# A change to a kernel

A Trainium2 kernel in raw Bass. Each change is traced through the code before it is run; then its result is given, and at the end why.

## The inputs

From the reference program:

~~~python
D_MODEL = 1024
BATCH = 1
SEQ = 512
DEPTH = 1
CHUNK = 64
MEM_LEN = 256
EPS = 1e-6
S5_WIDTH = D_MODEL // 2
S5_GROUP_DIM = 16
S5_GROUPS = S5_WIDTH // S5_GROUP_DIM
S5_STATE = 64
SGU_WIDTH = D_MODEL // 2
SGU_GROUPS = 4
SGU_GROUP_DIM = SGU_WIDTH // SGU_GROUPS
SGU_BLOCK = 2 * CHUNK
XA_HEADS = 4
XA_HEAD_DIM = 128
XA_WIDTH = XA_HEADS * XA_HEAD_DIM
N_BRANCHES = 3
D_FF = -(-8 * D_MODEL // (3 * 256)) * 256
SPLITS = (S5_WIDTH, S5_WIDTH + SGU_WIDTH, S5_WIDTH + 2 * SGU_WIDTH,
          S5_WIDTH + 2 * SGU_WIDTH + XA_WIDTH)
IN_WIDTH = S5_WIDTH + 2 * SGU_WIDTH + XA_WIDTH + N_BRANCHES * D_MODEL
kernel_name = "hybrid_s5_gmlp_memxattn_block"
~~~

The reference program's inputs, by name, type and shape:

~~~text
x: float32 [1, 512, 1024]
mem: float32 [1, 256, 1024]
g_mix: float32 [1, 1024]
w_in: float32 [1, 1024, 5120]
b_gate: float32 [1, 3072]
a_re: float32 [1, 32, 64]
a_im: float32 [1, 32, 64]
log_dt: float32 [1, 32]
bm_re: float32 [1, 32, 64, 16]
bm_im: float32 [1, 32, 64, 16]
cm_re: float32 [1, 32, 16, 64]
cm_im: float32 [1, 32, 16, 64]
d_skip: float32 [1, 512]
w_glu: float32 [1, 512, 512]
b_glu: float32 [1, 512]
g_sgu: float32 [1, 512]
beta_sgu: float32 [1, 512]
w_s: float32 [1, 4, 128, 128]
b_s: float32 [1, 4, 128]
g_mem: float32 [1, 1024]
w_kv: float32 [1, 1024, 1024]
w_a_out: float32 [1, 512, 1024]
w_b_out: float32 [1, 512, 1024]
w_c_out: float32 [1, 512, 1024]
w_out: float32 [1, 1024, 1024]
g_ffn: float32 [1, 1024]
w_gate: float32 [1, 1024, 2816]
w_up: float32 [1, 1024, 2816]
w_down: float32 [1, 2816, 1024]
g_final: float32 [1024]
~~~

## The kernel

This version passes the check below. Parts that the changes do not touch are left out, as marked.

~~~python
from contextlib import ExitStack
import concourse.bass as bass
import numpy as np
from concourse import mybir
P = 128
D = 1024
T = 512
M = 256
KD = D // P
WB = 512
KB = WB // P
FF = 2816
KF = FF // P
HALF = T // 2
HEADS = 4
EPS = 1e-6
SCALE = 128.0 ** -0.5
TILE = 1024
BLOCKS = 16
ROUND = 4
ROUNDS = BLOCKS // ROUND
L = 4
NC = T // L
CH = 32
T_ZA, T_ZV = 0, 4
T_QK = 8
T_VU = 16
T_J1 = 24
T_J2 = T_J1 + 6 * 4
T_GLU = T_J2 + 4
T_WO = T_J2 + 14
T_FF = T_WO + KD
T_DN = T_FF + 4 * (KF // 2)
TILES = T_DN + KF
PAIRS = KF // 2
GROUPS = ((0, 2), (2, 5), (5, 8), (8, 11))
UNITS = PAIRS + 2 * len(GROUPS)
# ... lines 38 to 43 stand in the diff
C_ID = C_BGLU + 4
C_ARE = C_ID + P
C_AIM, C_LDT = C_ARE + 16, C_ARE + 32
C_BRE = C_ARE + 48
C_BIM = C_BRE + 256
C_CRE = C_BIM + 256
C_CIM = C_CRE + 256
C_D = C_CIM + 256
N_SMALL = C_D + 16
TWO_PI = 2 * np.pi
ROUNDER = 12582912.0
PI_HI = 6.28125
PI_MID = float(np.float32(round((TWO_PI - PI_HI) * 2 ** 20) / 2 ** 20))
PI_LO = float(np.float32(TWO_PI - PI_HI - PI_MID))
HALF_PI = float(np.float32(np.pi / 2))
SIN_MAX = 3.1415925
def build(nc, xt_d, xtok_d, mem_d, mtok_d, small_d, sgu_d, row_d, w_d, mix_d, half_d, out_d):
    F = mybir.dt.float32
    R = mybir.dt.float32r
    ACT = mybir.ActivationFunctionType
    ALU = mybir.AluOpType
    AX = mybir.AxisListType.X
    ds = bass.ds
    with ExitStack() as ctx:
        def sem(name):
            return ctx.enter_context(nc.semaphore(name))
        base = (nc.sbuf_base + 63) // 64 * 64
        def at(name, off, shape, dt=F):
            return nc.alloc_sbuf_tensor_at(name, shape, dt, offset=off)
        o_raw = base
        o_hi = o_raw + RAW * 4096
        o_lo = o_hi + NS * 4096
        o_x = o_lo + NS * 4096
        o_h = o_x + 16384
        o_a = o_h + 32768
        o_b = o_a + 16384
        o_c = o_b + 32768
        o_u = o_c + 32768
        o_e = o_u + 8192
        o_f = o_e + 16384
        o_g = o_f + 8192
        o_uc = o_g + 6144
        o_s = o_uc + 8192
# ... lines 87 to 105 left out
        UNIT_SLOT = (0, 1, 2, 3, 4, 5, 6, 0, 1, 2, 6)
        UNIT_DVE = (6, 8)
        UNIT_POOL = tuple(k for k in range(PAIRS) if k not in UNIT_DVE)
        s1 = at("s1", o_raw, [P, 2, WB])
        s5 = at("s5", o_raw + 4096, [P, 2, WB])
        u2 = at("u2", o_hi, [P, 2, WB])
        u3 = at("u3", o_s + (4 * C_BRE + 63) // 64 * 64, [P, 2, WB])
# ... lines 113 to 115 left out
        raw3 = [at(f"raw3_{i}", o, [P, 3, WB]) for i, o in enumerate((o_h, o_h + 6144, o_h + 24576))]
        hi3 = [at(f"hi3_{i}", o, [P, 3, WB], R) for i, o in enumerate((o_h + 12288, o_e))]
        lo3 = [at(f"lo3_{i}", o, [P, 3, WB], R) for i, o in enumerate((o_h + 18432, o_e + 6144))]
# ... lines 119 to 121 left out
        vM = at("vM", o_a + 12288, [P, 2, WB])
        mgf = at("mgf", o_a, [P, KD, T])
        vtok = at("vtok", o_b, [P, 4, WB])
        mtok = at("mtok", o_b, [P, 2, D])
        ug = at("ug", o_b + 8192, [P, KB, T])
        sgu = at("sgu", o_b + 16384, [P, 4, WB])
        prob = at("prob", o_b + 24576, [P, 8, M])
        bb_tmp = at("bb_tmp", o_b + 24576, [P, 4, BLOCKS, 16])
        ba = [at(f"ba{i}", o_b + 2048 * i, [P, ROUND, L, CH]) for i in range(2)]
        gt = [at(f"gt{i}", o_b + 4096 + 2048 * i, [P, ROUND, P]) for i in range(2)]
        ca = [[at(f"ca{j}_{i}", o + 2560 * i, [P, ROUND, L + 1, CH]) for i in range(2)]
              for j, o in enumerate((o_b + 8192, o_u))]
        toep = at("toep", o_b + 16384, [P, ROUND, P])
        rot = [at(f"rot{i}", o_b + 20480 + 2048 * i, [P, ROUND, NC]) for i in range(4)]
        st = [at(f"st{i}", o_b + 28672 + 2048 * i, [P, ROUND, NC]) for i in range(2)]
        ya_hi = at("ya_hi", o_b, [P, KB, T], R)
        ya_lo = at("ya_lo", o_b + 8192, [P, KB, T], R)
        y2f = at("y2f", o_b + 16384, [P, 2, T])
        mg_hi = at("mg_hi", o_b, [P, KD, T], R)
        mg_lo = at("mg_lo", o_b + 16384, [P, KD, T], R)
        m_hi = at("m_hi", o_c, [P, KD, M], R)
        m_lo = at("m_lo", o_c + 8192, [P, KD, M], R)
        yb_hi = at("yb_hi", o_c, [P, KB, T], R)
        yb_lo = at("yb_lo", o_c + 8192, [P, KB, T], R)
        y2_hi = at("y2_hi", o_c, [P, KB, T], R)
        y2_lo = at("y2_lo", o_c + 8192, [P, KB, T], R)
        tab_tmp = at("tab_tmp", o_c + 16384, [P, 4, BLOCKS, NC // 2])
        pow_tmp = at("pow_tmp", o_c + 16384, [P, 4, 2, BLOCKS, 16])
        o_hiT = at("o_hiT", o_c + 16384, [P, HEADS, T], R)
        o_loT = at("o_loT", o_c + 24576, [P, HEADS, T], R)
        uT = at("uT", o_u, [P, KB, T])
        ops = at("ops", o_a, [P, 4, 2, PAIRS, HALF], R)
        op4 = at("op4", o_f, [P, 2, PAIRS, HALF], R)
        second = at("second", o_a + 2 * PAIRS * HALF * 4, [P, PAIRS, T])
        second_lo = at("second_lo", o_a + 2 * PAIRS * HALF * 4, [P, PAIRS, T], R)
        second_hi = at("second_hi", o_a, [P, PAIRS, T], R)
        assert o_a + 8 * PAIRS * HALF * 4 == o_e and o_f + 2 * PAIRS * HALF * 4 == o_s
        xtok = at("xtok", o_b + 8192, [P, 4, D])
        cosT = at("cosT", o_e, [P, BLOCKS, NC])
        sinT = at("sinT", o_e + 8192, [P, BLOCKS, NC])
        odd = at("odd", o_e, [P, T])
# ... lines 163 to 168 stand in the diff
        mrstd = at("mrstd", o_f + 1024, [P, M])
        pT = at("pT", o_f, [P, 2, 2, T])
        yaf = at("yaf", o_f, [P, KB, T])
        mf = at("mf", o_f, [P, 2, T])
        sq = at("sq", o_g, [P, 2, T])
        sqsum = at("sqsum", o_g + 4096, [P, T])
        th = at("th", o_g, [P, 2, T])
        prod = at("prod", o_g + 4096, [P, T])
        xdiag = at("xdiag", o_g, [P, 4, P])
        mdiag = at("mdiag", o_g + 2048, [P, 2, P])
        uc = at("uc", o_uc, [P, BLOCKS, NC])
        small = at("small", o_s, [P, N_SMALL])
        s5p = at("s5p", o_d, [P, 20, BLOCKS])
        o_d2 = o_d + 1280
        ones = at("ones", o_d2, [P, P])
        rstd = at("rstd", o_d2 + 512, [P, T])
        o_d3 = o_d2 + 2560
        (eps, hbias, tstd, trstd, mtstd, mtrstd, tssq) = (
            at(n, o_d3 + 128 * i, shape) for i, (n, shape) in enumerate((
                ("eps", [P, 1]), ("hbias", [P, 28]), ("tstd", [P, 4]), ("trstd", [P, 4]),
                ("mtstd", [P, 2]), ("mtrstd", [P, 2]), ("tssq", [P, 6]))))
        assert o_d3 + 128 * 7 <= nc.sbuf_usable_end, o_d3 + 128 * 7 - nc.sbuf_usable_end
        (stats, mv, vrs, vstd, smx, snm, ssum, srec) = (
            at(n, o_s + (4 * C_BRE + 63) // 64 * 64 + 128 * i, shape) for i, (n, shape) in enumerate((
                ("stats", [P, 4, 6]), ("mv", [P, 4, 2]), ("vrs", [P, 4]), ("vstd", [P, 4]),
                ("smx", [P, 16]), ("snm", [P, 16]), ("ssum", [P, 16]), ("srec", [P, 16]))))
        bank = [ctx.enter_context(nc.psum_tensor(f"bank{i}", [P, T], F)) for i in range(8)]
        ident = small[:, C_ID:C_ID + P]
        def fv(t):
            return t.bitcast(F)
        def flat(ap):
            return ap.rearrange("p a b -> p (a b)")
        def sems(names):
            return [sem(n) for n in names.split()]
        raw_loaded = [sem(f"raw_loaded{i}") for i in range(RAW)]
        first_loaded = [sem(f"first_loaded{i}") for i in range(4)]
        w_rounded, w_ready, w_half, first_rounded = sems("w_rounded w_ready w_half first_rounded")
        w_used = sem("w_used")
        X_PARTS = ((0, 1), (1, 2), (2, 3), (3, 4), (4, 6), (6, 8))
        x_loaded = [sem(f"x_loaded{i}") for i in range(len(X_PARTS))]
        vec_loaded, small_loaded, mem_loaded, sgu_loaded = sems(
            "vec_loaded small_loaded mem_loaded sgu_loaded")
        xtok_loaded = [sem(f"xtok_loaded{i}") for i in range(4)]
        mtok_loaded = sem("mtok_loaded")
        consts, wst_masked, hbias_ready, tables_ready = sems("consts wst_masked hbias_ready tables_ready")
        dve_step = sem("dve_step")
        NORM_KEYS = {"x": ("hi", "lo"), "m": ("hi", "lo"), "f": ("sq", "sum", "ssq", "std", "hi", "lo")}
        norms = {n: dict(zip(keys, sems(" ".join(f"{n}_{k}" for k in keys)))) for n, keys in NORM_KEYS.items()}
        tok_sq, tok_std, diag_x, diag_m, wide_x, wide_m, rstd_ready, mrstd_ready = sems(
            "tok_sq tok_std diag_x diag_m wide_x wide_m rstd_ready mrstd_ready")
        za_taken, zv_taken, zq_taken, k_taken, v_taken, zu_scaled, zu_ready = sems(
            "za_taken zv_taken zq_taken k_taken v_taken zu_scaled zu_ready")
        var_ready, vstd_ready, vln_ready = sems("var_ready vstd_ready vln_ready")
        sgu_done, sgu_taken, yb_f, yb_hi_s, yb_lo_s = sems("sgu_done sgu_taken yb_f yb_hi_s yb_lo_s")
        sc_done, mx_ready, exp_done, srec_ready, p_ready = sems("sc_done mx_ready exp_done srec_ready p_ready")
        pt_done, pt_act, pt_dve, pv_done, o_hi_s, o_lo_s = sems("pt_done pt_act pt_dve pv_done o_hi_s o_lo_s")
        dt_ready, ang_ready, trig_ready = sems("dt_ready ang_ready trig_ready")
        j1_g, j1_th, j1_merge = sems("j1_g j1_th j1_merge")
        uc_ready, pow_ready, pads_ready, ca0_ready, ba_ready, ca_ready = sems(
            "uc_ready pow_ready pads_ready ca0_ready ba_ready ca_ready")
        gt_done, gt_ready, toep_ready, vin_done, st_ready, y_done, y_taken = sems(
            "gt_done gt_ready toep_ready vin_done st_ready y_done y_taken")
        ya_hi_s, ya_lo_s, glu_th, y2_f, y2_hi_s, y2_lo_s = sems("ya_hi_s ya_lo_s glu_th y2_f y2_hi_s y2_lo_s")
        j2_g, j2_th, j2_prod, j2_m, j2_hi, j2_lo = sems("j2_g j2_th j2_prod j2_m j2_hi j2_lo")
        x1_ready = sem("x1_ready")
        ff_g, ff_u, ff_silu, ff_act, ff_sum, ff_hi, ff_lo = sems("ff_g ff_u ff_silu ff_act ff_sum ff_hi ff_lo")
        mix_loaded, mixed, mix_stored, half_stored = sems("mix_loaded mixed mix_stored half_stored")
        unit_loaded = [sem(f"unit_loaded{i}") for i in range(7)]
        unit_half, unit_dve, p5_done, s1_ready, s5_ready = sems("unit_half unit_dve p5_done s1_ready s5_ready")
        load3 = [sem(f"load3_{i}") for i in range(3)]
        rounded3, ready3, used3 = sems("rounded3 ready3 used3")
        half_loaded = [sem(f"half_loaded{i}") for i in range(len(GROUPS))]
        half_hi, half_lo, sums_ready, p2_done, c_ready = sems("half_hi half_lo sums_ready p2_done c_ready")
        x1_turned, dn_done, o_sq, o_bias, o_std, o_rec, x2g_ready = sems(
            "x1_turned dn_done o_sq o_bias o_std o_rec x2g_ready")
        row_loaded, out_dve, out_act, out_stored = sems("row_loaded out_dve out_act out_stored")
        def before(eng, *sems):
            for x in sems:
                eng.drain().then_inc(x, 1)
        SCORE_BANK, PT_BANK = (0, 2, 0, 0), (2, 2, 0, 2)
        SGU_BANK = (6, 7, 0, 1)
        J2_TILE = [T_J2 + t for t in (0, 1, 2, 3, 6, 7, 10, 11)]
        J2_OUT = [T_J2 + t for t in (8, 9, 12, 13)]
        Y_BANK, G_BANK = (2, 3, 6, 7), (0, 1, 4, 5)
        OUT_BANK = ((0, 2), (1, 3), (4, 6), (5, 7))
        OUT_ORDER = (2, 3, 0, 1)
        def pieces(u):
            return 3 if u < PAIRS else GROUPS[(u - PAIRS) % 4][1] - GROUPS[(u - PAIRS) % 4][0]
        def loads(u):
            return 3 if u < PAIRS else 1 if u >= PAIRS + 4 else pieces(u)
        def loaded3(u):
            return 16 * sum(loads(x) for x in range(u % 3, u + 1, 3))
        class Steps:
            def __init__(self, eng, s):
                self.eng, self.s, self.base, self.n = eng, s, 0, 0
            def go(self, ins):
                ins.then_inc(self.s, 1)
                self.n += 1
            def wait(self):
                self.eng.wait_ge(self.s, self.base + self.n)
            def link(self, ins):
                self.go(ins)
                self.wait()
            def enter(self, i, per):
                self.outer, self.per = self.base + self.n, per
                self.base, self.n = self.base + self.n + i * per, 0
            def leave(self, count):
                assert self.n == self.per, self.n
                self.base, self.n = self.outer + count * self.per, 0
        block = ctx.enter_context(nc.Block())
        @block.sync
        def _(sp):
            def load_weights(s, t, tile):
                sp.dma_start(raw[:, s, :], tile).then_inc(raw_loaded[s], 16)
            def load_x(i):
                k0, k1 = X_PARTS[i]
                sp.dma_start(xT[:, k0:k1, :], xt_d[:, k0:k1, :]).then_inc(x_loaded[i], 16)
            def load_first(t, j):
                c = slice(j * TILE // 2, (j + 1) * TILE // 2)
                sp.dma_start(raw[:, t, c], w_d[t, :, c]).then_inc(first_loaded[2 * t + j], 16)
            def next_weights(t):
                sp.wait_ge(w_ready, t + 1 - RAW)
                load_weights(t % RAW, t, w_d[t, :, :])
            sp.dma_start(small[:, 0:C_BRE], small_d[:, 0:C_BRE]).then_inc(vec_loaded, 16)
            for k in range(4):
                load_first(k // 2, k % 2)
                load_x(k)
            load_x(4)
            next_weights(2)
            load_x(5)
            next_weights(3)
            for t in range(4):
                sp.dma_start(xtok[:, t, :], xtok_d[:, t, :]).then_inc(xtok_loaded[t], 16)
            next_weights(4)
            sp.dma_start(memf[:, :, :], mem_d).then_inc(mem_loaded, 16)
            sp.dma_start(small[:, C_BRE:N_SMALL], small_d[:, C_BRE:N_SMALL]).then_inc(small_loaded, 16)
            sp.dma_start(mtok[:, :, :], mtok_d).then_inc(mtok_loaded, 16)
            for t in range(5, 8):
# ... lines 307 to 340 stand in the diff
                    eng.wait_ge(unit_dve, UNIT_DVE.index(k) + 1)
                else:
                    eng.wait_ge(w_ready, T_DN + UNIT_POOL.index(k) + 1)
            def load_unit(k):
                if k < 2:
                    sp.wait_ge(w_ready, T_DN - 1 + k)
                elif 3 <= k < 6:
                    sp.wait_ge(w_used, T_DN)
                elif k == 6:
                    sp.wait_ge(mix_stored, 16 * PAIRS)
                elif k > 6:
                    unit_split(sp, {7: 0, 8: 1, 9: 2, 10: 6}[k])
                sp.wait_ge(mix_stored, 16 * (k + 1))
                slot, done = unit_raw[UNIT_SLOT[k]], unit_loaded[UNIT_SLOT[k]]
                sp.dma_start(slot[:, 0:WB], w_d[T_DN + 2 * k, :, 0:WB]).then_inc(done, 16)
                sp.dma_start(slot[:, WB:TILE], mix_d[k, :, WB:2 * WB]).then_inc(done, 16)
            def load_three(u):
                if u >= 3:
                    sp.wait_ge(ready3, u - 2)
                dst, done = raw3[u % 3], load3[u % 3]
                if u < PAIRS:
                    sp.dma_start(dst[:, 0, :], mix_d[u, :, 0:WB]).then_inc(done, 16)
                    sp.dma_start(dst[:, 1, :], mix_d[u, :, 3 * WB:4 * WB]).then_inc(done, 16)
                    sp.dma_start(dst[:, 2, :], w_d[T_DN + 2 * u + 1, :, WB:TILE]).then_inc(done, 16)
                    return
                k0, k1 = GROUPS[(u - PAIRS) % 4]
                if u < PAIRS + 4:
                    for k in range(k0, k1):
                        sp.dma_start(dst[:, k - k0, :], w_d[T_DN + 2 * k + 1, :, 0:WB]).then_inc(done, 16)
                else:
                    sp.dma_start(dst[:, 0:k1 - k0, :], mix_d[k0:k1, :, 2 * WB:3 * WB].rearrange("k p n -> p k n")
                                 ).then_inc(done, 16)
            def load_half(g):
                k0, k1 = GROUPS[g]
                sp.dma_start(second[:, k0:k1, :], half_d[k0:k1, :, :].rearrange("k p n -> p k n")
# ... lines 376 to 382 stand in the diff
            for k in range(6, PAIRS):
                load_unit(k)
            load_three(0)
            load_three(1)
            sp.wait_ge(w_used, T_DN + 9)
            load_three(2)
            sp.wait_ge(half_stored, 16 * (PAIRS + 1))
            sp.wait_ge(p5_done, 1)
            load_three(3)
            for g in range(4):
                load_three(4 + 2 * g)
                load_half(g)
                load_three(5 + 2 * g)
            sp.wait_ge(w_used, T_DN + PAIRS)
            sp.dma_start(g_row[:, :], row_d).then_inc(row_loaded, 16)
            for u in range(12, UNITS):
                load_three(u)
            for i, (t, n) in enumerate(((2, 0), (2, 1), (3, 0), (3, 1), (0, 0), (0, 1), (1, 0))):
                sp.wait_ge(out_dve, i + 1)
                cols = slice(n * T, (n + 1) * T)
                sp.dma_start(out_d[t, :, cols], y_out[:, t, cols]).then_inc(out_stored, 16)
            sp.wait_ge(out_stored, 16 * 8)
        @block.gpsimd
        def _(pool):
            nc.gpsimd.memset(ones[:, :], 1.0)
            nc.gpsimd.memset(eps[:, :], EPS).then_inc(consts, 1)
            def low_weights(s, t, rounded=None):
                pool.wait_ge(w_rounded, t - 1 if rounded is None else rounded)
                nc.gpsimd.tensor_tensor(w_lo[:, s, :], raw[:, s, :], fv(w_hi[:, s, :]),
                                        ALU.subtract).then_inc(w_ready, 1)
            def low_half(s, j):
                c = slice(j * TILE // 2, (j + 1) * TILE // 2)
                return nc.gpsimd.tensor_tensor(w_lo[:, s, c], raw[:, s, c], fv(w_hi[:, s, c]), ALU.subtract)
            def low_weights_in_halves(s, t):
                pool.wait_ge(w_rounded, t - 1)
                for j, done in enumerate((w_half, w_ready)):
                    low_half(s, j).then_inc(done, 1)
            for t in range(NS):
                for j, done in enumerate((w_half, w_ready)):
                    pool.wait_ge(first_rounded, 2 * t + j + 1)
                    low_half(t, j).then_inc(done, 1)
# ... lines 424 to 445 left out
            with nc.gpsimd.Fori(T_J1 // NS + 1, T_DN // NS) as i:
                for s in range(NS):
                    low_weights(s, i * NS + s)
            for k in UNIT_POOL:
                pool.wait_ge(w_rounded, T_DN + k - 1)
                r, hi, lo = unit_raw[UNIT_SLOT[k]], fv(unit_hi[k % 3]), unit_lo[k % 3]
                if k == 0:
                    nc.gpsimd.tensor_tensor(lo, r, hi, ALU.subtract).then_inc(w_ready, 1)
                    continue
                for c, done in ((slice(WB, TILE), unit_half), (slice(0, WB), w_ready)):
                    nc.gpsimd.tensor_tensor(lo[:, c], r[:, c], hi[:, c], ALU.subtract).then_inc(done, 1)
        @block.scalar
        def _(act):
# ... lines 459 to 494 left out
            for t in range(4):
                act.wait_ge(xtok_loaded[t], 16)
# ... lines 497 to 599 left out
            def half_tanh(buf, src, bias):
                return nc.scalar.activation(buf, src, ACT.Tanh, bias=bias, scale=0.5)
            def gate(n, m, done, col):
                act.wait_ge(j1_g, 4 * m + done)
# ... lines 604 to 614 left out
            def spread_c(m):
                if m >= 2:
                    act.wait_ge(y_done, m - 1)
# ... lines 618 to 625 left out
            def take_y(m, qs):
                act.wait_ge(y_done, m + 1)
# ... lines 628 to 638 left out
            for m in range(ROUNDS):
# ... lines 640 to 649 left out
                if m + 1 < ROUNDS:
# ... lines 651 to 672 left out
            round_weights(T_J2 + 2)
            gate0(0)
            take_y(3, (0, 1))
            round_weights(T_J2 + 3)
            take_y(3, (2, 3))
            act.wait_ge(y_taken, ROUNDS)
# ... lines 679 to 682 left out
            round_weights(T_J2 + 4)
            gate0(2)
            round_weights(T_J2 + 5)
# ... lines 686 to 689 left out
            for t in range(8, 11):
                round_weights(T_J2 + t)
            round_merged(0)
            round_merged(1)
            round_weights(T_J2 + 11)
# ... lines 695 to 698 left out
            round_weights(T_J2 + 12)
            gate0(6)
            round_weights(T_J2 + 13)
# ... lines 702 to 732 left out
            with nc.scalar.Fori(1, PAIRS - 1) as i:
# ... lines 734 to 738 left out
            def round_unit(k):
                act.wait_ge(unit_loaded[UNIT_SLOT[k]], 32 * (UNIT_SLOT[:k + 1].count(UNIT_SLOT[k])))
                act.wait_ge(w_used, T_DN + k - (1 if k < 2 else 2))
                nc.scalar.activation(unit_hi[k % 3], unit_raw[UNIT_SLOT[k]], ACT.Copy).then_inc(w_rounded, 1)
            def round_three(u):
                act.wait_ge(load3[u % 3], loaded3(u))
                if u == 0:
                    act.wait_ge(w_ready, T_DN + 6)
# ... lines 747 to 762 left out
            act.wait_ge(w_used, T_DN)
            round_three(0)
            act.wait_ge(ff_lo, PAIRS + 1)
            act.wait_ge(mix_stored, 16 * PAIRS)
            act.wait_ge(half_stored, 16 * (PAIRS + 1))
            round_three(1)
            act.wait_ge(w_used, T_DN + PAIRS)
# ... lines 770 to 814 left out
        def _(dve):
# ... lines 816 to 818 left out
            def tt(out, a, b, op):
                return V.tensor_tensor(out, a, b, op)
            def low_tile(s, hi, lo, src, gain, k):
                dve.wait_ge(s["hi"], k + 1)
                V.scalar_tensor_tensor(lo[:, k, :], src[:, k, :], small[:, gain + k:gain + k + 1], fv(hi[:, k, :]),
                                       ALU.mult, ALU.subtract).then_inc(s["lo"], 1)
# ... lines 825 to 832 left out
            link(V.tensor_scalar(T0, TH, 1.0 / TWO_PI, ROUNDER, ALU.mult, ALU.add))
            link(V.tensor_scalar(T1, T0, ROUNDER, None, ALU.subtract))
            link(V.scalar_tensor_tensor(T0, T1, -PI_HI, TH, ALU.mult, ALU.add))
            link(V.scalar_tensor_tensor(T2, T1, -PI_MID, T0, ALU.mult, ALU.add))
            link(V.scalar_tensor_tensor(T0, T1, -PI_LO, T2, ALU.mult, ALU.add))
# ... lines 838 to 840 left out
            V.tensor_scalar(RC, T2, -1.0, HALF_PI, ALU.mult, ALU.add).then_inc(ang_ready, 1)
# ... lines 842 to 852 left out
            go(V.tensor_scalar(T2, ARE, -1.0, None, ALU.add))
            link(tt(T3, T0, T1, ALU.add))
# ... lines 855 to 858 left out
            link(tt(T3, T0, T1, ALU.add))
# ... lines 860 to 866 left out
            link(tt(T3, T0, T1, ALU.subtract))
# ... lines 868 to 873 left out
            def turn_squared(re, im, rs, is_):
# ... lines 875 to 878 left out
                go(tt(re, T0, T1, ALU.subtract))
# ... lines 880 to 889 left out
            def table_half(n, parts):
                q = [tab_tmp[:, j, :, 0:n] for j in range(4)]
                pair = ((cosT, ER, sinT, EI, ALU.subtract, cosT), (sinT, ER, cosT, EI, ALU.add, sinT))
# ... lines 893 to 897 left out
            def table_sum(n, j):
                q = [tab_tmp[:, i, :, 0:n] for i in range(4)]
                return tt((cosT, sinT)[j][:, :, n:2 * n], q[2 * j], q[2 * j + 1], (ALU.subtract, ALU.add)[j])
# ... lines 901 to 909 left out
            def token_scale(n, count, std_, rec, diag, done):
                dve.wait_ge(tok_std, count)
                link(V.reciprocal(rec, std_))
                tt(diag, ident.unsqueeze(1).to_broadcast([P, n, P]), rec.unsqueeze(2).to_broadcast([P, n, P]),
                   ALU.mult).then_inc(done, 1)
# ... lines 915 to 939 left out
            go(tt(bpow[0][:, L - 1, :, :], bb_tmp[:, 0, :, :], bb_tmp[:, 1, :, :], ALU.subtract))
            link(tt(bpow[1][:, L - 1, :, :], bb_tmp[:, 2, :, :], bb_tmp[:, 3, :, :], ALU.add))
            def times(to, of, a_re, a_im, conj, n):
# ... lines 943 to 949 left out
                go(tt(to[0], q[0], q[1], ALU.add if conj else ALU.subtract))
                link(tt(to[1], q[2], q[3], ALU.subtract if conj else ALU.add))
# ... lines 952 to 967 left out
            def center_v(c):
                link(V.scalar_tensor_tensor(vtok[:, c, :], vtok[:, c, :], mv[:, c, 0:1], sgu[:, 0, :],
                                            ALU.subtract, ALU.mult))
            def scale_v(c):
                V.scalar_tensor_tensor(vtok[:, c, :], vtok[:, c, :], vrs[:, c:c + 1], sgu[:, 1, :],
                                       ALU.mult, ALU.add).then_inc(vln_ready, 1)
# ... lines 974 to 1006 left out
            def low_o(h):
                dve.wait_ge(o_hi_s, h + 1)
                tt(o_loT[:, h, :], bank[4 + h % 2][:, :], fv(o_hiT[:, h, :]), ALU.subtract).then_inc(o_lo_s, 1)
# ... lines 1010 to 1012 left out
            def add_mix_bias(g):
# ... lines 1014 to 1018 left out
                tt(th[:, g % 2, :].rearrange("p (b t) -> p b t", b=4),
                   bank[b][:, :].rearrange("p (b t) -> p b t", b=4), bias, ALU.add).then_inc(sgu_taken, 1)
# ... lines 1021 to 1024 left out
            def low_yb(g):
                dve.wait_ge(yb_hi_s, g + 1)
                tt(yb_lo[:, g, :], ug[:, g, :], fv(yb_hi[:, g, :]), ALU.subtract).then_inc(yb_lo_s, 1)
# ... lines 1028 to 1075 left out
            for m in range(ROUNDS):
# ... lines 1077 to 1082 left out
                def merge(first, n):
# ... lines 1084 to 1087 left out
                    if first:
                        V.scalar_tensor_tensor(dst, th[:, n, :], 1.0, bank[2 + n][:, :], ALU.add, ALU.mult
                                               ).then_inc(j1_merge, 1)
                    else:
                        V.scalar_tensor_tensor(prod[:, :], th[:, n, :], 1.0, bank[2 + n][:, :], ALU.add,
                                               ALU.mult).then_inc(j1_merge, 1)
                        dve.wait_ge(j1_merge, val)
                        link(tt(dst, dst, prod[:, :], ALU.add))
# ... lines 1096 to 1100 left out
                for q in range(ROUND):
                    rows = slice(CH * q, CH * q + CH)
                    go(V.tensor_copy(toep[0:CH, q, CH:P], bank[6][rows, CH:P]))
                    go(V.scalar_tensor_tensor(toep[0:CH, q, 0:CH], ident[rows, rows], small[rows, C_D + 4 * m + q:C_D + 4 * m + q + 1],
                                              bank[6][rows, 0:CH], ALU.mult, ALU.add))
# ... lines 1106 to 1120 left out
                go(tt(rot[0][:, :, :], rot[0][:, :, :], rot[1][:, :, :], ALU.add))
                link(tt(rot[2][:, :, :], rot[2][:, :, :], rot[3][:, :, :], ALU.subtract))
                for b in range(ROUND):
                    decay = s5p[:, 15, 4 * m + b:4 * m + b + 1].to_broadcast([P, NC])
                    go(V.tensor_tensor_scan(rot[1][:, b, :], decay, rot[0][:, b, :], 0.0, ALU.mult, ALU.add))
                    go(V.tensor_tensor_scan(rot[3][:, b, :], decay, rot[2][:, b, :], 0.0, ALU.mult, ALU.add))
                scale_gate(0, 2)
                steps.wait()
                rre, rim = rot[1][:, :, 0:NC - 1], rot[3][:, :, 0:NC - 1]
                cos, sin = cosT[:, blocks, 0:NC - 1], sinT[:, blocks, 0:NC - 1]
                q0, q2 = rot[0][:, :, 0:NC - 1], rot[2][:, :, 0:NC - 1]
                go(tt(q0, rre, cos, ALU.mult))
                go(tt(q2, rim, sin, ALU.mult))
                steps.wait()
                link(tt(st[0][:, :, 1:NC], q0, q2, ALU.subtract))
                go(tt(q0, rre, sin, ALU.mult))
                go(tt(q2, rim, cos, ALU.mult))
                steps.wait()
                tt(st[1][:, :, 1:NC], q0, q2, ALU.add).then_inc(st_ready, 1)
                scale_gate(1, 3)
                merge(False, 0)
                merge(False, 1)
            def scale_gate0(g):
                dve.wait_ge(w_used, J2_TILE[g] + 1)
                if g >= 4:
                    dve.wait_ge(j2_prod, g - 3)
                tt(zg[:, g % 4, :], bank[G_BANK[g % 4]][:, :], rstd[:, :], ALU.mult).then_inc(j2_g, 1)
            def merge0(g):
                dve.wait_ge(w_used, J2_OUT[g // 2] + 1)
                dve.wait_ge(j2_th, g + 1)
                if g:
                    dve.wait_ge(j2_m, g)
                V.scalar_tensor_tensor(prod[:, :], zg[:, g % 4, :], 1.0, bank[Y_BANK[g % 4]][:, :],
                                       ALU.add, ALU.mult).then_inc(j2_prod, 1)
                dve.wait_ge(j2_prod, g + 1)
                if g >= 2:
                    dve.wait_ge(j2_lo, g - 1)
                V.scalar_tensor_tensor(mf[:, g % 2, :], prod[:, :], 0.5, mgf[:, g, :], ALU.mult, ALU.add
                                       ).then_inc(j2_m, 1)
# ... lines 1160 to 1172 stand in the diff
                    if c >= 2:
                        dve.wait_ge(y2_lo_s, c - 1)
                    V.scalar_tensor_tensor(y2f[:, c % 2, :], th[:, c % 2, :], 1.0, yaf[:, c, :], ALU.add, ALU.mult
                                           ).then_inc(y2_f, 1)
                for c in (2 * t, 2 * t + 1):
# ... lines 1178 to 1183 stand in the diff
                if g == 4:
                    dve.drain().then_inc(x1_ready, 4)
                low_merged(g)
# ... lines 1187 to 1193 stand in the diff
                dve.wait_ge(part, 32)
            V.memset(sqsum[:, :], 0.0).then_inc(s["sum"], 1)
            for c in range(KD):
                dve.wait_ge(w_used, T_WO + c + 1)
                V.scalar_tensor_tensor(xT[:, c, :], bank[c][:, :], 0.5, xT[:, c, :], ALU.mult, ALU.add
                                       ).then_inc(x1_ready, 1)
                dve.wait_ge(x1_ready, c + 5)
                dve.wait_ge(s["hi"], c + 1)
                V.scalar_tensor_tensor(h_lo[:, c, :], xT[:, c, :], small[:, C_GFFN + c:C_GFFN + c + 1], fv(h_hi[:, c, :]),
                                       ALU.mult, ALU.subtract).then_inc(s["lo"], 1)
                dve.wait_ge(s["sq"], c + 1)
                dve.wait_ge(s["sum"], c + 1)
                tt(sqsum[:, :], sqsum[:, :], sq[:, c % 2, :], ALU.add).then_inc(s["sum"], 1)
            before(dve, ff_g, ff_u, ff_lo)
            dve.drain().then_inc(half_stored, 16)
            dve.wait_ge(s["std"], 1)
            V.reciprocal(rstd[:, :], std[:, :]).then_inc(rstd_ready, 1)
            dve.wait_ge(rstd_ready, 2)
# ... lines 1212 to 1231 stand in the diff
                        dve.wait_ge(half_stored, 16 * i + 16)
                    tt(hidden, bank[2 + n][:, :], rstd[:, :], ALU.mult).then_inc(ff_u, 1)
                    dve.wait_ge(ff_u, 2 * i + (n + 2))
                    dve.wait_ge(ff_silu, 2 * i + (n + 1))
                    tt(hidden, hidden, silu[:, n, :], ALU.mult).then_inc(ff_act, 1)
                dve.wait_ge(ff_act, 2 * i + 2)
                tt(s_1, a21, a22, ALU.add).then_inc(ff_sum, 1)
                tt(s_3, a11, a21, ALU.subtract).then_inc(ff_sum, 1)
                dve.wait_ge(ff_sum, 4 * i + 1)
                tt(s_2, s_1, a11, ALU.subtract).then_inc(ff_sum, 1)
                dve.wait_ge(ff_sum, 4 * i + 3)
                tt(s_4, a12, s_2, ALU.subtract).then_inc(ff_sum, 1)
                dve.wait_ge(ff_hi, 2 * i + 1)
                tt(ops[:, :, 1, ds(i, 1), :].rearrange("p a k n -> p a (k n)"), parts[:, 1:5, :],
                   fv(ops[:, :, 0, ds(i, 1), :].rearrange("p a k n -> p a (k n)")), ALU.subtract)
# ... lines 1247 to 1252 stand in the diff
                tt(lo3[u % 2][:, 0:n, :], raw3[u % 3][:, 0:n, :], fv(hi3[u % 2][:, 0:n, :]), ALU.subtract
                   ).then_inc(ready3, 1)
            def low_half(g):
                k0, k1 = GROUPS[g]
                dve.wait_ge(half_hi, g + 1)
                tt(second_lo[:, k0:k1, :], second[:, k0:k1, :], fv(second_hi[:, k0:k1, :]), ALU.subtract
                   ).then_inc(half_lo, 1)
            for k in UNIT_DVE:
                dve.wait_ge(w_rounded, T_DN + k - 1)
                tt(unit_lo[k % 3], unit_raw[UNIT_SLOT[k]], fv(unit_hi[k % 3]), ALU.subtract).then_inc(unit_dve, 1)
            low_three(0)
            low_three(1)
            dve.wait_ge(p5_done, 1)
            for j in range(2):
                V.tensor_copy(s5[:, j, :], bank[6 + j][:, :]).then_inc(s5_ready, 1)
            for u in range(2, 5):
                low_three(u)
            for g in range(4):
                low_half(g)
                low_three(5 + 2 * g)
                if g < 3:
                    low_three(6 + 2 * g)
            dve.wait_ge(used3, PAIRS)
            dve.wait_ge(s1_ready, 2)
            for j in range(2):
                go(tt(u2[:, j, :], bank[j][:, :], s1[:, j, :], ALU.add))
            low_three(12)
            steps.wait()
            for j in range(2):
                ins = tt(u3[:, j, :], bank[2 + j][:, :], u2[:, j, :], ALU.add)
            ins.then_inc(sums_ready, 1)
            dve.wait_ge(s5_ready, 2)
            dve.wait_ge(sums_ready, 1)
            go(tt(flat(u2[:, :, :]), flat(u2[:, :, :]), flat(s5[:, :, :]), ALU.add))
            low_three(13)
            steps.wait()
            dve.wait_ge(used3, PAIRS)
            for j in range(2):
                tt(u2[:, j, :], bank[6 + j][:, :], u2[:, j, :], ALU.add).then_inc(c_ready, 1)
            go(tt(flat(s5[:, :, :]), flat(s5[:, :, :]), flat(u3[:, :, :]), ALU.add))
# ... lines 1293 to 1295 left out
            for j in range(2):
                tt(s5[:, j, :], bank[2 + j][:, :], s5[:, j, :], ALU.add).then_inc(c_ready, 1)
            low_three(15)
            def bias(i, t):
                dve.wait_ge(o_sq, i + 1)
                V.tensor_scalar(obias[:, t:t + 1], ssq1[:, t:t + 1], 1.0 / D, EPS, ALU.mult, ALU.add).then_inc(o_bias, 1)
# ... lines 1302 to 1310 left out
            for j in range(2):
# ... lines 1312 to 1315 left out
                tt(s1[:, j, :], bank[4 + j][:, :], s1[:, j, :], ALU.add).then_inc(c_ready, 1)
# ... lines 1317 to 1328 left out
            for j in range(2):
                dve.wait_ge(dn_done, j + 1)
                tt(u3[:, j, :], bank[j][:, :], u3[:, j, :], ALU.add).then_inc(c_ready, 1)
# ... lines 1332 to 1335 left out
        def _(pe):
# ... lines 1337 to 1361 left out
            def square_sum(s, b, width, count):
                pe.wait_ge(s["sum"], count)
                mm(bank[b][:, 0:width], ones[:, :], sqsum[:, 0:width], start=True, stop=True).then_inc(s["ssq"], 1)
            def wide_rows(b, diag, n, done):
                mm(bank[b][:, 0:n], ones[:, :], flat(diag), start=True, stop=True).then_inc(done, 1)
            def za_step(k):
# ... lines 1368 to 1374 left out
                w = [weight(t, j, c * P, P, WB) for c in range(KB)]
# ... lines 1376 to 1390 left out
            def zv_step(j, cs):
                for c in cs:
                    product(bank[4 + c][:, :], [x[:, c * P:(c + 1) * P] for x in h(j)], weight(0, j, 0, WB, WB),
# ... lines 1394 to 1403 left out
            product(bank[7][:, :], [x[:, c * P:(c + 1) * P] for x in h(1)], weight(0, 1, 0, WB, WB),
                    False, False).then_inc(w_used, 1)
            for t in range(1, 4):
# ... lines 1407 to 1411 left out
                for j in range(2):
                    if j:
                        tile_ready(T_ZV + t)
                    for c in range(4):
                        k = 2 * t + j
                        ins = product(bank[4 + c][:, :], [x[:, c * P:(c + 1) * P] for x in h(k)],
                                      weight(t, j, 0, WB, WB), False, k == KD - 1)
# ... lines 1419 to 1451 left out
            def value_weights(t):
                tile = T_VU + 2 * t
                pe.wait_ge(w_half, tile + 1)
                for j in range(2):
# ... lines 1456 to 1458 left out
                    for c in range(2):
                        ins = product(bank[4 + c][:, :], [x[:, c * P:(c + 1) * P] for x in pair(m_hi, m_lo, k)],
                                      weight(0, j, 0, WB, WB), k == 0, k == KD - 1)
# ... lines 1462 to 1513 left out
            def responses(m):
                pe.wait_ge(y_taken, max(m - 1, 0))
                pe.wait_ge(st_ready, m)
# ... lines 1517 to 1524 left out
                ins.then_inc(y_done, 1)
# ... lines 1526 to 1546 left out
            for m in range(ROUNDS):
                t0 = T_J1 + 6 * m
                def gate(j, b, free):
                    if free > 0:
                        pe.wait_ge(j1_g, free)
                    elif b == 1:
# ... lines 1553 to 1590 left out
            responses(ROUNDS)
# ... lines 1592 to 1650 left out
            with nc.tensor.Fori(1, KF // 2) as i:
# ... lines 1652 to 1667 left out
            for k in range(PAIRS):
                if k in UNIT_DVE:
                    pe.wait_ge(unit_dve, UNIT_DVE.index(k) + 1)
                elif k:
                    pe.wait_ge(unit_half, UNIT_POOL.index(k))
                else:
                    tile_ready(T_DN)
                pe.wait_ge(ff_lo, k + 2)
                left, right = ((unit_hi[k % 3][:, c], unit_lo[k % 3][:, c]) for c in (slice(0, WB), slice(WB, TILE)))
# ... lines 1677 to 1680 left out
                if k in UNIT_POOL[1:]:
                    tile_ready(T_DN + UNIT_POOL.index(k))
# ... lines 1683 to 1732 left out
def _stream(w_in, w_kv, w_glu, w_a, w_b, w_c, w_out, w_gate, w_up, w_down):
# ... lines 1734 to 1739 left out
    za, zu, zv, zq, gates = np.split(w_in, [WB, 2 * WB, 3 * WB, 4 * WB], axis=1)
# ... lines 1741 to 1744 left out
    for c in range(KB):
        columns(zq, c)
        columns(w_kv[:, :WB], c)
    for c in range(KB):
        rows(w_kv[:, WB:], 2 * c, 2)
# ... lines 1750 to 1774 left out
def kernel(**inputs):
# ... lines 1776 to 1797 left out
    wide = [np.broadcast_to(v.reshape(1, WB), (P, WB)) for v in (a["g_sgu"][0], a["beta_sgu"][0], a["b_s"][0])]
    mix = a["w_s"][0].transpose(2, 0, 1).reshape(P, WB)
    arrays = {
# ... lines 1801 to 1805 left out
        "sgu_dram": np.ascontiguousarray(np.stack([*wide, mix], axis=1)),
# ... lines 1807 to 1813 left out
    args += [nc.dram_tensor(n, shape, mybir.dt.float32, kind="Internal").ap()
             for n, shape in (("mix_dram", (PAIRS, P, 4 * WB)), ("half_dram", (PAIRS, P, T)))]
# ... lines 1816 to 1819 left out
~~~

## The check

Each version is built for the chip and then run in the instruction-level simulator with its race detector on. The run must end, and the outputs must be finite and agree with the reference within bounds. A version can fail by a data race, a semaphore race, a deadlock, NaN or inf, wrong values, a read of memory that it has not written, or a refusal by the build. The simulator fills memory that was never written with NaN and refuses most reads of bytes that still belong to an earlier tile. The race detector takes semaphore waits and drains, with what follows from them, as order. Queue order serves between TensorE's matmuls and transposes, except in the row-tile case below; on another engine it does not order a compute instruction's write after an earlier compute instruction's read, whatever the distance. It also counts as data races, when nothing orders them, two engines on one PSUM bank and 32-partition quadrant, reads included; two matmuls from different row tiles of one tiling mode into one bank and quadrant; and two Pool instructions in which different Q7 cores both read or both write the same 16 partitions, the cores being counted from each operand's start partition. A wait on an engine's compute instruction covers its earlier compute instructions. Most reads of SBUF or PSUM bytes last written under another tensor's name are refused, padding included.

## Change 1, to the kernel above

~~~diff
--- before.py
+++ after.py
@@ -38,6 +38,7 @@
 WARM_UP = 10
 RAW = 2
 NS = 2
+AHEAD = 6
 C_GMIX, C_GMEM, C_GFFN, C_GFIN = 0, 8, 16, 24
 C_BGATE = 32
 C_BGLU = C_BGATE + 24
@@ -163,6 +164,7 @@
         parts = at("parts", o_e + 2048, [P, 6, HALF])
         silu = at("silu", o_e + 4096, [P, 2, T])
         mix = at("mix", o_e + 8192, [P, 4, WB])
+        mix_ring = [mix, at("mix_b", o_uc, [P, 4, WB]), at("mix_c", o_u, [P, 4, WB])]
         zg = at("zg", o_e, [P, 4, T])
         std = at("std", o_s + (4 * C_BRE + 63) // 64 * 64, [P, T])
         mstd = at("mstd", o_f, [P, M])
@@ -307,34 +309,51 @@
                 next_weights(t)
             sp.wait_ge(tok_sq, 4)
             sp.dma_start(sgu[:, :, :], sgu_d).then_inc(sgu_loaded, 16)
+            def load_mix(n, buf):
+                t = T_DN + 2 * n
+                sp.dma_start(buf[:, :, :].rearrange("p (a b) n -> p a (b n)", a=2),
+                             w_d[t:t + 2, :, :].rearrange("a p n -> p a n")).then_inc(mix_loaded, 16)
+            def keep_mix(n, buf):
+                sp.wait_ge(mixed, 4 * (n + 1))
+                sp.dma_start(mix_d[n, :, :], buf[:, :, :].rearrange("p a n -> p (a n)")).then_inc(mix_stored, 16)
+            def mix_ahead(t):
+                n, odd_tile = divmod(t - T_J2 - 2, 2)
+                if odd_tile or n < 0:
+                    return
+                if 2 <= n < AHEAD + 2:
+                    keep_mix(n - 2, mix_ring[(n - 2) % 3])
+                if n < AHEAD:
+                    if n == 0:
+                        sp.wait_ge(st_ready, ROUNDS)
+                    elif n < 3:
+                        sp.wait_ge(y_done, ROUNDS)
+                    else:
+                        sp.wait_ge(mix_stored, 16 * (n - 2))
+                    load_mix(n, mix_ring[n % 3])
             for t in range(8, T_WO):
                 next_weights(t)
+                mix_ahead(t)
                 if t == T_J2 - 2:
                     sp.wait_ge(ba_ready, ROUNDS)
                     sp.wait_ge(ca_ready, ROUNDS)
                     for i in range(len(X_PARTS)):
                         load_x(i)
-            def load_pair(i):
-                t = T_DN + 2 * i
-                sp.dma_start(mix[:, :, :].rearrange("p (a b) n -> p a (b n)", a=2),
-                             w_d[t:t + 2, :, :].rearrange("a p n -> p a n")).then_inc(mix_loaded, 16)
-            def store_mix(i):
-                sp.wait_ge(mixed, 4 * (i + 1))
-                sp.dma_start(mix_d[i, :, :], mix[:, :, :].rearrange("p a n -> p (a n)")).then_inc(mix_stored, 16)
             def store_half(i):
                 sp.wait_ge(ff_act, 2 * (i + 1))
                 sp.dma_start(half_d[i, :, :], odd[:, :]).then_inc(half_stored, 16)
             for t in range(T_WO, T_DN):
                 next_weights(t)
+                mix_ahead(t)
                 i, j = divmod(t - T_FF, 4)
                 if i == 0 and j == 3:
                     sp.wait_ge(x1_ready, 5)
-                    load_pair(0)
-                if i > 0 and j == 2:
-                    store_mix(i - 1)
+                    load_mix(AHEAD, mix)
+                if 0 < i <= PAIRS - AHEAD and j == 2:
+                    keep_mix(AHEAD + i - 1, mix)
+                if 0 < i < PAIRS - AHEAD and j == 3:
+                    sp.wait_ge(mix_stored, 16 * (AHEAD + i))
+                    load_mix(AHEAD + i, mix)
                 if i > 0 and j == 3:
-                    sp.wait_ge(mix_stored, 16 * i)
-                    load_pair(i)
                     store_half(i - 1)
             def unit_split(eng, k):
                 if k in UNIT_DVE:
@@ -376,7 +395,6 @@
                              ).then_inc(half_loaded[g], 16)
             for k in range(3):
                 load_unit(k)
-            store_mix(PAIRS - 1)
             for k in range(3, 6):
                 load_unit(k)
             store_half(PAIRS - 1)
@@ -1160,13 +1178,27 @@
             def low_merged(g):
                 dve.wait_ge(j2_hi, g + 1)
                 tt(mg_lo[:, g, :], mf[:, g % 2, :], fv(mg_hi[:, g, :]), ALU.subtract).then_inc(j2_lo, 1)
+            def mix_sums(buf, count):
+                b11, b12, b21, b22 = (buf[:, j, :] for j in range(4))
+                tt(b22, b22, b12, ALU.subtract).then_inc(mixed, 1)
+                dve.wait_ge(mixed, count + 1)
+                tt(b12, b12, b11, ALU.subtract).then_inc(mixed, 1)
+                dve.wait_ge(mixed, count + 2)
+                tt(b11, b22, b11, ALU.add).then_inc(mixed, 1)
+                dve.wait_ge(mixed, count + 3)
+                tt(b21, b21, b11, ALU.subtract).then_inc(mixed, 1)
+            def mixed_ahead(n):
+                dve.wait_ge(mix_loaded, 16 * (n + 1))
+                mix_sums(mix_ring[n % 3], 4 * n)
             scale_gate0(0)
             scale_gate0(1)
+            mixed_ahead(0)
             for c in range(KB):
                 dve.wait_ge(ya_hi_s, c + 1)
                 tt(ya_lo[:, c, :], yaf[:, c, :], fv(ya_hi[:, c, :]), ALU.subtract).then_inc(ya_lo_s, 1)
             scale_gate0(2)
             scale_gate0(3)
+            mixed_ahead(1)
             for t in range(2):
                 for c in (2 * t, 2 * t + 1):
                     dve.wait_ge(glu_th, c + 1)
@@ -1178,6 +1210,8 @@
                     dve.wait_ge(y2_hi_s, c + 1)
                     tt(y2_lo[:, c, :], y2f[:, c % 2, :], fv(y2_hi[:, c, :]), ALU.subtract).then_inc(y2_lo_s, 1)
             dve.wait_ge(y2_lo_s, KB)
+            mixed_ahead(2)
+            mixed_ahead(3)
             for g in (0, 2, 4, 6):
                 merge0(g)
                 merge0(g + 1)
@@ -1187,7 +1221,11 @@
                 low_merged(g + 1)
                 if g < 4:
                     scale_gate0(g + 4)
+                    if g == 2:
+                        mixed_ahead(4)
                     scale_gate0(g + 5)
+                    if g == 2:
+                        mixed_ahead(5)
             s = norms["f"]
             dve.wait_ge(j2_lo, KD)
             for part in x_loaded:
@@ -1212,20 +1250,14 @@
             even = parts[:, 0:2, :].rearrange("p a n -> p (a n)")
             a21, a11, s_1, s_2, s_3, s_4 = (parts[:, j, :] for j in range(6))
             a22, a12 = odd[:, 0:HALF], odd[:, HALF:T]
-            b11, b12, b21, b22 = (mix[:, j, :] for j in range(4))
-            with nc.vector.Fori(0, PAIRS) as i:
+            def hidden_pair(i, sums):
                 for n in range(2):
                     dve.wait_ge(w_used, 4 * i + (T_FF + n + 1))
                     dve.wait_ge(ff_lo, i + 1)
                     tt(silu[:, n, :], bank[n][:, :], rstd[:, :], ALU.mult).then_inc(ff_g, 1)
-                dve.wait_ge(mix_loaded, 16 * i + 16)
-                tt(b22, b22, b12, ALU.subtract).then_inc(mixed, 1)
-                dve.wait_ge(mixed, 4 * i + 1)
-                tt(b12, b12, b11, ALU.subtract).then_inc(mixed, 1)
-                dve.wait_ge(mixed, 4 * i + 2)
-                tt(b11, b22, b11, ALU.add).then_inc(mixed, 1)
-                dve.wait_ge(mixed, 4 * i + 3)
-                tt(b21, b21, b11, ALU.subtract).then_inc(mixed, 1)
+                if sums:
+                    dve.wait_ge(mix_loaded, 16 * i + 16 * (AHEAD + 1))
+                    mix_sums(mix, 4 * i + 4 * AHEAD)
                 for n, hidden in enumerate((even, odd[:, :])):
                     dve.wait_ge(w_used, 4 * i + (T_FF + n + 3))
                     if n:
@@ -1247,6 +1279,10 @@
                 dve.wait_ge(ff_hi, 2 * i + 2)
                 tt(op4[:, 1, ds(i, 1), :], parts[:, 5:6, :], fv(op4[:, 0, ds(i, 1), :]), ALU.subtract
                    ).then_inc(ff_lo, 1)
+            with nc.vector.Fori(0, PAIRS - AHEAD) as i:
+                hidden_pair(i, True)
+            with nc.vector.Fori(PAIRS - AHEAD, PAIRS) as i:
+                hidden_pair(i, False)
             def low_three(u):
                 dve.wait_ge(rounded3, u + 1)
                 n = pieces(u)
~~~

### Trace

**Step 1. The diff, hunk by hunk.**
- Constants: `AHEAD = 6`.
- Buffers: `mix_ring` holds `mix` (o_e+8192), `mix_b` (o_uc) and `mix_c` (o_u), each 8192 bytes per partition.
- SP: `load_mix`, `keep_mix` and `mix_ahead` replace `load_pair` and `store_mix`. Pairs 0..5 move into the J2/WO phase and pairs 6..10 stay in the FF phase. Semaphores: `mix_loaded`, `mixed`, `mix_stored`, `st_ready`, `y_done`.
- SP tail: `store_mix(PAIRS - 1)` is removed.
- DVE: `mix_sums` and `mixed_ahead(0..5)` are placed among the gate work.
- DVE loop: split into Fori(0,5) with sums and Fori(5,11) without.

**Step 2. Numbers.** T_J2=48, T_WO=62, T_FF=70, T_DN=114, PAIRS=11. `mix_ahead(t)` acts at t=50,52,...,64 with n=0..7. Loads happen for n=0..5 and keeps of n-2 for n=2..7, so pairs 0..5 are each loaded and stored once. For t<50, n is negative and it returns, t=46 giving (-2,0). At t=66, n=8 and both conditions fail.

**Step 3. Are the ring bytes free?** `mix` covers sinT. Its last printed reads are `rre*sin` in round 3. They complete before `st[1]` increments `st_ready` to 4, and load 0 waits `st_ready, ROUNDS`. `zg` ends at o_e+8192, below it.

`uc` is 16*128*4 = 8192 bytes, so `mix_b` fits. `ca[1]` uses 5120 bytes at o_u and `uT` 8192, so `mix_c` fits. Loads 1 and 2 wait `y_done` 4, which PE gives after the last `responses`. Its matmul lines are left out, and so are the unit slot addresses. Every printed user of these bytes is earlier, and each load fills its buffer under the name that is then read.

**Step 4. Can the early waits block?** At t=50 SP has already issued tile 50 and then waits `st_ready` 4. Round 3 uses tiles 42..47, so it can finish. At t=52, `y_done` 4 needs `responses(4)`, whose printed waits are `y_taken` 3 and `st_ready` 4. Neither needs tile 53.

DVE's `mixed_ahead(0)` follows `scale_gate0(1)`, which waits w_used 50. Load 0 is behind w_ready 49 and st_ready 4 only. `mixed_ahead(1)` needs load 1, whose `y_done` 4 already precedes the ya work. No cycle shows on the printed lines.

**Step 5. DVE arithmetic.** `mix_sums(buf, count)` waits count+1, +2 and +3. Ahead calls use counts 0,4,...,20. In Fori(0,5) the count is 4*i+24, so i=0 gives 24 and i=4 gives 40, ending at 44. Loads are waited at 16*i+112: i=0 is 112, the seventh load; i=4 is 176, the eleventh. The counts agree.

In the FF phase, keeps 6..10 occur at i=1..5 and loads 7..10 at i=1..4. The last keep waits `mixed` 44 and is now issued at i=5, before the `load_unit` calls. The removed tail store is therefore accounted for. All operands are fp32 SBUF tensors on VectorE, which is legal.

**Step 6. Which increments can meet the `mix_loaded` waits?** The old code had one load in flight: load i was issued after the store of i-1, which waited `mixed`, which followed the wait on load i-1.

Now load 0 is issued at t=50. Before load 1 at t=52, SP passes `next_weights(51)` (w_ready 50), `next_weights(52)` (w_ready 51) and `y_done` 4. At n=1 the line `if 2 <= n < AHEAD + 2` is false, so no `mixed` wait stands between them.

Does w_ready 51 imply that load 0 landed? It comes from Pool after ACT's `round_weights(T_J2 + 2)`, which stands before `gate0(0)` and even before `take_y(3, ...)`. Nothing printed there follows `mixed_ahead(0)`. `y_done` 4 follows `st_ready`, which DVE gives before it too. Load 1 can thus be issued while load 0 is in flight, and both increment `mix_loaded`.

DVE then executes `dve.wait_ge(mix_loaded, 16 * (n + 1))` with n=0, value 16. Increments of load 0 and of load 1 can both fill that count. The Trainium skill's DMA page says that completion is not FIFO per issuing engine, and that two DMAs in flight on one semaphore let a wait pass before the first has landed. One SP queue does not close this.

**Step 7. A middle trip.** At n=2, `keep_mix(0)` waits `mixed` 4, so load 0 is finished by then. Load 1 may still be pending when load 2 is issued, and `mixed_ahead(1)` waits 32, which load 2's increments can help meet.

**Step 8. The `mix_stored` waits.** At n=3, `keep_mix(1)` is issued after `mixed` 8, with store 0 possibly still in flight. The next wait is `16 * (n - 2)` = 16. Stores 0 and 1 both increment it, so 16 may be reached with store 0 incomplete. The same shape repeats at n=4 (32) and n=5 (48).

The other semaphores behave differently. `raw_loaded`, `xtok_loaded`, `half_loaded` and `unit_loaded` are split per slot or part, and `load3` waits for whole totals.

**Step 9. The handover to `load_mix(AHEAD, mix)`.** Load 6 writes ring slot 0 at t=73. The last user of slot 0 is pair 3, stored by `keep_mix(3)` at t=60. The last `mix_stored` wait before t=73 is 48 at t=60, sized for stores 0..2. Keeps 4 and 5 wait only `mixed`. `sp.wait_ge(x1_ready, 5)` concerns DVE work. No `mix_stored` wait between the store's read of `mix` and load 6's write is sized for store 3.

**Step 10. Weighing.** The shared-count fault on `mix_loaded` comes first, at DVE's first `mixed_ahead(0)` wait, since load 1 has no order against load 0 or against that wait. The `mix_stored` race at n=3 follows. The first is a property of the wait graph and does not depend on which DMA happens to be slow. A data race report is the nearest alternative. The version is forecast to fail by a semaphore race on `mix_loaded`.

Verdict before the run: it fails with a semaphore race (chance of passing: 6 in 100).

### Result

The version failed with a semaphore race.

~~~text
SemaphoreRace: DVE (I-2369) waits for semaphore $214 mix_loaded >= 16, which can be met by SP (I-305) (incremented it to 16) and also by SP (I-311) (incremented it to 32): on hardware the wait may pass after either.
~~~

## Trying a fix

Steps 6 to 9 found this. SP (I-305) and SP (I-311) are loads 0 and 1; the DVE wait is `mixed_ahead(0)`'s. Each issue must follow its predecessor's full count. The same wait in `keep_mix` mends `mix_stored`: `keep_mix(4)` then waits 64, which finishes store 3 before load 6.

~~~diff
--- before.py
+++ after.py
@@ -311,8 +311,10 @@
             sp.dma_start(sgu[:, :, :], sgu_d).then_inc(sgu_loaded, 16)
             def load_mix(n, buf):
+                sp.wait_ge(mix_loaded, 16 * n)
                 t = T_DN + 2 * n
                 sp.dma_start(buf[:, :, :].rearrange("p (a b) n -> p a (b n)", a=2),
                              w_d[t:t + 2, :, :].rearrange("a p n -> p a n")).then_inc(mix_loaded, 16)
             def keep_mix(n, buf):
+                sp.wait_ge(mix_stored, 16 * n)
                 sp.wait_ge(mixed, 4 * (n + 1))
                 sp.dma_start(mix_d[n, :, :], buf[:, :, :].rearrange("p a n -> p (a n)")).then_inc(mix_stored, 16)
~~~

Load n now follows all increments of loads 0 to n-1, so a later load cannot fill an earlier count; stores behave alike. Early loads and two stores may no longer overlap their own kind, but the three buffers stay. The new waits need only DMAs already issued, so they close no cycle. The remaining risk is a left-out user of the bytes at `o_uc` or `o_u`, or a left-out wait. That risk is moderate and a pass is likely. Chance of passing: 84 in 100.

The patched version passed the check.

The run confirms the patch under the check; the patched version was not run on a chip. It does not test the `keep_mix` hunk alone, so that hunk is not proven by itself. "Each issue must follow its predecessor's full count" is too strong: a semaphore per ring slot, waited on in `mixed_ahead`, would also separate the loads. The patch cures the fault and keeps the ring, but gives up overlap between two ring loads and between two stores.

## Why change 1 failed

A wait for at least a count is sound when every increment it did not count is ordered after the wait, or after the increments it counted. The old loop met this because `load_pair(i)` followed `store_mix(i - 1)`, which waited `mixed`.

A chip would be exposed: the Trainium skill's DMA page says completion is not FIFO per issuing engine, and that two DMAs in flight on one semaphore let a wait pass before the first has landed, which it reports seen on trn2.

The trace in hindsight. The forecast was right, and step 6 decided it. Steps 3 and 7 each hold a false sentence, and neither changes the forecast. Step 3 says that every printed user of the ring's bytes is earlier, but the FF phase later writes `op4` over the bytes of `mix_b` and `ops` over those of `mix_c`, and `lo3_1` later takes part of `mix`; the trace did not check the order against these. Step 7 says that `mixed` 4 means load 0 is finished, but `mixed` 4 follows DVE's wait for 16, which by step 6 can pass before load 0 has landed. Step 3 left the unit slot addresses and the `responses` matmuls unseen, and steps 4 and 6 rest on printed lines around left-out ones; the result settles the missing order of step 6, and the passing run reports no fault in those bytes. The fault of step 8 was not reported by any run. In the patched version store 1 is issued only after `mix_stored` has reached 16, so the wait for 16 at n=3 counts store 0 alone, and `keep_mix(5)`, at t=64, waits 80 before load 6 is issued at t=73.

To carry over. When a change turns one DMA buffer into a ring, check for every wait on a shared completion count whether a later DMA on that semaphore can be issued while a DMA that the count stands for may still be in flight, for loads and stores alike.
